# A change to a kernel

A Trainium2 kernel in Tile. Each change is traced through the code before it is run; then its result is given, and at the end why.

## The inputs

From the reference program:

~~~python
D_MODEL = 1024
BATCH = 1
SEQ = 128
DEPTH = 2
DEC_BATCH = 1
DEC_SEQ = 256
PAST_LEN = 128
GRID_W = 64
HEAD_DIM = 64
HY_CH = 256
NA_HEADS = 6
GQA_Q_HEADS = 6
GQA_KV_HEADS = 2
MIX_WIDTH = HY_CH + NA_HEADS * HEAD_DIM + GQA_Q_HEADS * HEAD_DIM
IN_WIDTH = 3 * HY_CH + 3 * NA_HEADS * HEAD_DIM + (GQA_Q_HEADS + 2 * GQA_KV_HEADS) * HEAD_DIM
D_FF = 2816
N_ADA = 9
SHORT_CONV = 3
HY_BANDS = 16
HY_EMB = 1 + 2 * HY_BANDS
HY_FILT_W = 64
HY_DECAY_TARGET = 1e-2
HY_FAST_PCT = 0.3
HY_SLOW_PCT = 1.5
NA_ROWS = 8
NA_COLS = 16
NA_QCOLS = 16
NA_KCOLS = 32
GQA_WINDOW = 128
BLK = 128
ROPE_BASE = 10000.0
EPS = 1e-6
NEG_INF = -1e30
kernel_name = "hymba_style_hyena_natten_swa_diffusion_step"
~~~

The reference program's inputs, by name, type and shape:

~~~text
x_prompt: float32 [1, 128, 1024]
x_sample: float32 [1, 256, 1024]
cache_na_k: float32 [1, 2, 128, 6, 64]
cache_na_v: float32 [1, 2, 128, 6, 64]
cache_gqa_k: float32 [1, 2, 128, 2, 64]
cache_gqa_v: float32 [1, 2, 128, 2, 64]
c: float32 [1, 1024]
c_ctx: float32 [1024]
ada_w: float32 [2, 1024, 9216]
ada_b: float32 [2, 9216]
norm_g: float32 [2, 3, 1024]
ffn_w1: float32 [2, 2, 1024, 2816]
ffn_w3: float32 [2, 2, 1024, 2816]
ffn_w2: float32 [2, 2, 2816, 1024]
w_in: float32 [2, 1024, 2560]
w_out: float32 [2, 1024, 1024]
hy_conv_w: float32 [2, 3, 768]
hy_conv_b: float32 [2, 768]
hy_filt_w1: float32 [2, 33, 64]
hy_filt_b1: float32 [2, 64]
hy_filt_w2: float32 [2, 64, 64]
hy_filt_b2: float32 [2, 64]
hy_filt_w3: float32 [2, 64, 512]
hy_freq: float32 [2, 2, 64]
hy_skip: float32 [2, 256]
na_q_g: float32 [2, 64]
na_k_g: float32 [2, 64]
na_rpb: float32 [2, 6, 15, 31]
gqa_q_g: float32 [2, 64]
gqa_k_g: float32 [2, 64]
gqa_sink: float32 [2, 6]
~~~

## The kernel

This version passes the check below. Parts that the changes do not touch are left out, as marked.

~~~python
import math
import numpy as np
import concourse.bass as bass
from concourse import mybir
F32 = mybir.dt.float32
F32R = mybir.dt.float32r
I32 = mybir.dt.int32
BF16 = mybir.dt.bfloat16
AF = mybir.ActivationFunctionType
ALU = mybir.AluOpType
P = 128
D = 1024
KD = D // P
NCTX = 128
NLAT = 256
NT = NCTX + NLAT
DEPTH = 2
D_FF = 2816
MF = D_FF // P
MG = 3
W2CUT = ((0, 8), (8, 15), (15, 22))
NRAW = 4
NTP = 50
# ... lines 24 to 38 stand in the diff
LATE0 = 1
PAIRD = True
LDEL = 2
HDVE = (1, 3, 5, 7)
NADA = 9
HD = 64
NH = 6
HY = 256
# ... lines 47 to 54 left out
for _name, _w in (
    ("ada_b", DEPTH * NADA * KD), ("norm_g", DEPTH * 3 * KD), ("conv_w", DEPTH * 3 * 6), ("conv_b", DEPTH * 6),
    ("skip", DEPTH * 2), ("naq", DEPTH), ("nak", DEPTH), ("fb", 2), ("freq", 2), ("fscale", 3), ("sel", 4),
# ... lines 58 to 68 left out
def _build(ctx, tc, nc, A):
    cst = ctx.enter_context(tc.tile_pool(name="cst", bufs=1))
    rawp = ctx.enter_context(tc.tile_pool(name="rawp", bufs=NRAW))
    hip = ctx.enter_context(tc.tile_pool(name="hip", bufs=NSPL))
    lop = ctx.enter_context(tc.tile_pool(name="lop", bufs=NSPL))
    adap = ctx.enter_context(tc.tile_pool(name="adap", bufs=NADAB))
    tp = ctx.enter_context(tc.tile_pool(name="tp", bufs=NTP))
    ptp = ctx.enter_context(tc.tile_pool(name="ptp", bufs=1))
    smp = ctx.enter_context(tc.tile_pool(name="smp", bufs=16))
    psp = ctx.enter_context(tc.tile_pool(name="psp", bufs=4, space=bass.MemoryType.PSUM))
    ctx.enter_context(tc.manual_schedule())
    V, S, T = nc.vector, nc.scalar, nc.tensor
    def tt(name, dt=F32, w=388):
        return tp.tile([P, w], dt, tag="t", name=name)
    def ps(name, tag="b"):
        return psp.tile([P, 512], F32, tag=tag, name=name)
    def sm(name, w=64, dt=F32):
        t = smp.tile([P, 64], dt, tag="s", name=name)
        return t[:, :w]
    def load(src, dst):
        nc.sync.dma_start(out=dst, in_=src)
        return dst
    side = load
    def order2(nk, n, flip):
        if flip:
            return [(k, i) for i in range(n) for k in range(nk)]
        return [(k, i) for k in range(nk) for i in range(n)]
    xT = [cst.tile([P, NT], F32, name=f"xT{j}") for j in range(KD)]
    cb = cst.tile([P, 2, D], F32, name="cb")
    ct = cb[:, 0, :KD * 32].rearrange("p (k o) -> p k o", o=32)
    sml = cst.tile([P, NSM], F32, name="sml")
    ident = cst.tile([P, P], F32, name="ident")
    kft = [None, cst.tile([P, 6, HY], F32, name="kft1")]
    def small(name, i, n=1):
        o = SM[name][0] + i
        return sml[:, o:o + n]
    mod = [cst.tile([P, NADA, KD, 2], F32, name=f"mod{l}") for l in range(DEPTH)]
    gsc = [cst.tile([P, 3, KD, 2], F32, name=f"gsc{l}") for l in range(DEPTH)]
    gb0 = cst.tile([P, KD], F32, name="gb0")
    junk = cst.tile([P, D], BF16, name="junk")
    mh = [cst.tile([P, 386], F32R, name=f"mh{k}") for k in range(KD)]
    ml = [cst.tile([P, 386], F32R, name=f"ml{k}") for k in range(KD)]
    accq = cst.tile([P, NT], F32, name="accq")
    ones = cst.tile([P, P], F32, name="ones")
    V.memset(ones, 1.0)
    def split(src, hi, lo):
        S.activation(hi, src, AF.Copy)
        V.tensor_tensor(lo, src, hi.bitcast(F32), op=ALU.subtract)
    jobs = []
    for l in range(DEPTH):
        for f in range(2):
            jobs += [(A["w13a"][l, f, k], 2 * MG * P) for k in range(KD)]
            jobs += [(A["w13"][l, f, m, q], KD * P) for m in range(MF - MG) for q in range(2)]
            for j in range(KD):
                jobs += [(A["w2"][l, f, j, :, a * P:b * P], (b - a) * P) for a, b in W2CUT]
            if f == 0:
                for g in (0, 1, 2, 3, 6, 5, 4):
                    if g == 6:
# ... lines 127 to 134 stand in the diff
    def issue(upto):
        while state["dma"] < min(upto, len(jobs)):
            src, n = jobs[state["dma"]]
            raw = rawp.tile([P, 1024], F32, tag="raw", name="raw")
            load(src, raw[:, :n])
            raws[state["dma"]] = raw
            state["dma"] += 1
    def ahead(upto=None):
        lim = state["cur"] + AHEAD if upto is None else upto
        while state["split"] < min(lim, len(jobs)):
            c = state["split"]
            issue(c + 1)
            raw, n = raws.pop(c), jobs[c][1]
            hi = hip.tile([P, 1024], F32R, tag="hi", name="whi")
            lo = lop.tile([P, 1024], F32R, tag="lo", name="wlo")
            split(raw[:, :n], hi[:, :n], lo[:, :n])
            splits[c] = hi, lo
            state["split"] += 1
            issue(c + NRAW)
    def get():
        b = state["cur"]
        ahead(b + 1)
        state["cur"] += 1
        return splits.pop(b)
    adaq = []
    def ada_load():
        if pend:
            u = pend.pop()
            w = adap.tile([P, D], F32, tag="ada", name="adaw")
            load(A["ada"][u], w)
            adaq.append((u, w))
    def ada_half(l, p, j, v, w):
        i, kind = divmod(p, 3)
        if kind == 1:
            dst, scale = gsc[l][:, i, j, v:v + 1], small("norm_g", (l * 3 + i) * KD + j)
        else:
            dst, scale = mod[l][:, p, j, v:v + 1], 0.5 if p in (2, 8) else 1.0
        V.tensor_tensor_reduce(
            out=junk, in0=w, in1=cb[:, v, :], scale=scale, scalar=small("ada_b", (l * NADA + p) * KD + j),
            op0=ALU.mult, op1=ALU.add, accum_out=dst,
        )
    def ada_tables(l):
        for p in (2, 8):
            t = small("ada_b", (l * NADA + p) * KD, KD)
# ... lines 179 to 188 left out
        V.tensor_tensor(t, t, g.to_broadcast([P, n, 2]), op=ALU.add)
# ... lines 190 to 208 left out
    def ada_tick(rate):
        credit[0] += 2 * rate
        while credit[0] >= 1.0:
            credit[0] -= 1.0
            ada_next()
    def need(l, p, j):
        while (l, p, j) not in done:
            ada_next()
    firsts = {}
    def chunk_load(c):
        a, b = CHUNK[c]
        n = (b - a) * P
        firsts[c] = [[tt("adw", w=NT) for _ in range(2)] for _ in range(KD)]
        for k in range(KD):
            for q in range(2):
                load(A["ada0"][q, k, :, a * P:b * P], firsts[c][k][q][:, :n])
    adm = {}
    def chunk_rows(c):
# ... lines 227 to 233 left out
        rows = tt("adr", w=NT)
        S.activation(rows[:, :n], pm[:, :n], AF.Copy)
        adm[c] = pm, rows
    def chunk_cols(c):
        a, b = CHUNK[c]
        n = b - a
        pm, rows = adm.pop(c)
# ... lines 241 to 250 left out
        done.update((0, p, j) for p in range(2) for j in range(a, b))
    def mm3(out, a, b, start, stop):
        (ah, al), (bh, bl) = a, b
        T.matmul(out, ah, bh, start=start, stop=False)
        T.matmul(out, ah, bl, start=False, stop=False)
        T.matmul(out, al, bh, start=False, stop=stop)
# ... lines 257 to 260 left out
        V.tensor_scalar(a, ss, inv, EPS, op0=ALU.mult, op1=ALU.add)
        V.tensor_scalar(r.bitcast(I32), a.bitcast(I32), 1, None, op0=ALU.logical_shift_right)
        G.tensor_scalar(r.bitcast(I32), r.bitcast(I32), -1.0, float(0x5F3759DF), op0=ALU.mult, op1=ALU.add)
        for _ in range(3):
# ... lines 265 to 269 left out
    def square_chunk(j):
        acc = accq
        sq = acc if j == 0 else tt("sq", w=NT)
        S.activation(sq, xT[j], AF.Square)
        if j:
            V.tensor_tensor(acc, acc, sq, op=ALU.add)
# ... lines 276 to 292 left out
    def stats2(r, dg=None):
        dg = spread_r(r) if dg is None else dg
        pr = ps("pr")
        T.matmul(pr[:, :NT], ones, dg, start=True, stop=True)
        R = tt("R", w=NT)
# ... lines 298 to 305 left out
    def explicit(l, i, R, ks):
        hs = [tt("h", w=NT) for _ in ks]
# ... lines 308 to 320 left out
    def update(l, p, j, py):
        need(l, p, j)
        for v, a, b in SEG:
            V.scalar_tensor_tensor(
                xT[j][:, a:b], py[:, a:b], mod[l][:, p, j, v:v + 1], xT[j][:, a:b], op0=ALU.mult, op1=ALU.add
            )
    def ffn(l, f, first, after):
# ... lines 328 to 337 left out
        PP = [ps(f"up{n}", "ab"[n % 2]) for n in range(2 * MG)]
        hk = []
        for k in range(KD):
            if first and k:
                first(k)
            hi, lo = get()
# ... lines 344 to 357 left out
            elif k == STAT[f][1]:
                R = stats2(rs)
# ... lines 360 to 387 left out
        for m in range(MG, MF):
            PQ = [ps(f"up{q}", "ab"[q]) for q in range(2)]
# ... lines 390 to 392 left out
            if m == MG:
                W = [get(), get()]
                for k in range(KD):
# ... lines 396 to 398 left out
                    if not first and 8 + k in HPLAN[f]:
                        hk += explicit(l, i, R, HPLAN[f][8 + k])
                    if PAIRD and k == LATE0:
                        late(0, PP[0], PP[1])
                ahead()
                if PAIRD or first:
                    late(m, *PQ)
                    continue
            else:
                for q in range(2):
                    W = get()
                    for k in range(KD):
                        up(q, W, k)
                    ahead()
                    if q == 0:
                        ada_tick(rate[0])
            t1 = tt("t1", w=NT)
            S.activation(t1, PQ[0][:, :NT], AF.Silu)
            V.tensor_tensor(t1, PQ[1][:, :NT], t1, op=ALU.mult)
            finish(m, t1)
            if m > MG:
                ada_tick(rate[0])
# ... lines 421 to 424 left out
        for j in range(KD):
            py = ps("dn", "a")
            for a, b in W2CUT:
                hi, lo = get()
                for k in range(a, b):
                    s = slice((k - a) * P, (k - a + 1) * P)
                    mm3(py[:, :NT], (hi[:, s], lo[:, s]), G[k], k == 0, k == MF - 1)
                if b < MF or j < DLATE:
                    ahead()
                    if b < MF and j < KD - 1:
                        ada_tick(rate[1])
            update(l, 2 if f == 0 else 8, j, py)
            after(j)
# ... lines 438 to 446 stand in the diff
        V.tensor_scalar(kq, arg, 1.0 / (2.0 * math.pi), MAGIC, op0=ALU.mult, op1=ALU.add)
        V.tensor_scalar(kq, kq, MAGIC, None, op0=ALU.subtract)
        c1 = 6.28125
        c2 = float(np.float32(0.0019350051879882812))
        c3 = 2.0 * math.pi - c1 - c2
# ... lines 452 to 458 stand in the diff
            self.feats = load(A["feats"], tt("feats", w=NT)[:33])
            load(A["sml"], sml)
            self.fw2 = load(A["fw2"], tt("fw2", w=HD))
        def load_b(self):
            self.w3 = [load(A["fw3"][:, i * HY:(i + 1) * HY], tt("w3", w=HY)) for i in range(2)]
        def load_c(self):
# ... lines 465 to 494 stand in the diff
            pt = [ps("taps") for _ in range(DEPTH)]
            rows = [slice(l * HD, (l + 1) * HD) for l in range(DEPTH)]
            c = slice(t * P, (t + 1) * P)
            for i in range(2):
                for l in range(DEPTH):
# ... lines 500 to 547 stand in the diff
        def work(budget):
            for g in list(bg):
                if budget <= 0:
                    return
                try:
                    budget -= next(g)
                except StopIteration:
                    bg.remove(g)
        def drain(g):
            while g in bg:
                try:
                    next(g)
                except StopIteration:
                    bg.remove(g)
        X = {}
        def loads():
            X["dft"] = dft = [tt(f"dft{i}", w=384 if i == 0 else HY) for i in range(7)]
            side(A["dft0"], dft[0])
            for i in range(6):
                side(A["dft1"][:, i], dft[1 + i])
        def loads2():
            X["nakg"] = side(A["rows"][l, :, 518:], tt("nakg", w=NT))
# ... lines 570 to 574 left out
        def loads3():
            X["gqg0"] = side(A["rows"][l, :, :384], tt("gqg0", w=NT))
            X["gqg1"] = side(A["rows"][l, :, 384:518], tt("gqg1", w=P + 6))
# ... lines 578 to 583 left out
        nq8 = sm("nq8", 1)
        V.tensor_scalar(nq8, small("naq", l), 0.125, None, op0=ALU.mult)
        uc, tm = {}, {}
        def conv(n):
# ... lines 588 to 590 left out
            for v, a, e in SEG:
                S.activation(
# ... lines 593 to 595 left out
            w3 = [small("conv_w", (l * 3 + q) * 6 + n) for q in range(3)]
            V.tensor_scalar(o[:, 1:386], up[:, 0:385], w3[0], small("conv_b", l * 6 + n), op0=ALU.mult, op1=ALU.add)
            for q in (1, 2):
                V.scalar_tensor_tensor(o[:, 1:386], up[:, q:q + 385], w3[q], o[:, 1:386], op0=ALU.mult, op1=ALU.add)
# ... lines 600 to 602 left out
        for grp in range(2):
            for i in range(3):
                pu[grp * 3 + i] = ps(f"hy{i}", "ab"[grp])
            for kb in range(4):
                hi, lo = get()
                for kk, i in order2(2, 3, kb == 3):
                    k = kb * 2 + kk
                    s = slice(kk * 384 + i * P, kk * 384 + (i + 1) * P)
                    mm3(pu[grp * 3 + i][:, :386], (hi[:, s], lo[:, s]), (mh[k], ml[k]), k == 0, k == KD - 1)
                ahead()
                if (grp, kb) == (0, HYS[0]):
                    rs = stats1()
                if (grp, kb) == (0, 3):
                    dg = spread_r(rs)
                ada_tick(MIXRATE[l][grp])
                if (grp, kb) == (1, HYS[1]):
                    R = stats2(rs, dg)
                if grp == 1 and kb > HYS[1]:
                    n = KD // (3 - HYS[1]) if HYS[1] != 0 else 3
                    c = kb - HYS[1] - 1
                    hn = explicit(l, 1, R, range(n * c, min(n * c + n, KD)))
                    settle(hk)
                    hk = hn
                    tm[c] = deferred(pu[c], R, "hyt")
        Y = [[None, None] for _ in range(KD)]
        def emit_y(t, src):
            Y[t] = [tt(f"yh{t}", F32R, NT), tt(f"yl{t}", F32R, NT)]
            split(src, *Y[t])
        def conv_bg():
            settle(hk)
            yield 1.0
            for n in [n for n in range(6) if n not in tm]:
                tm[n] = deferred(pu[n], R, "hyt")
                yield 0.55
            for n in range(6):
                conv(n)
                yield 1.2
# ... lines 640 to 665 stand in the diff
            nh = n // HD
            ss = sm("ss", 3 * nh)
            for t in range(3):
                q2 = tt("q2", w=NT)
                S.activation(q2[:, :n], pts[t][:, lo:lo + n], AF.Square)
                V.tensor_reduce(
                    ss[:, t * nh:(t + 1) * nh], heads(q2[:, :n]), axis=mybir.AxisListType.X, op=ALU.add
                )
            return rsqrt(ss, 3 * nh, 1.0 / HD)
        def scaled(dst, src, r, t, n):
            nh = n // HD
            V.tensor_tensor(
                heads(dst), heads(src),
                r[:, t * nh:(t + 1) * nh].rearrange("p (h o) -> p h o", o=1).to_broadcast([P, nh, HD]), op=ALU.mult,
            )
        def turn(srcs, i, name):
            pt = ps(name)
            for t in range(3):
                T.transpose(pt[:, t * P:(t + 1) * P], srcs[t][:, i * P:(i + 1) * P], ident)
            return pt
        def na_post(pts, isk):
# ... lines 687 to 695 left out
            for i in range(3):
                pt = turn(pts, i, "qkt")
                if isk:
                    S.activation(X["kTN0"][:, i * P:(i + 1) * P], pt[:, :P], AF.Copy, scale=small("nak", l))
                    S.activation(X["kTN"][i][:, P:], pt[:, P:NT], AF.Copy, scale=small("nak", l))
                else:
                    S.activation(X["qTN"][i], pt[:, :NT], AF.Copy, scale=nq8)
            if isk:
                kg = tt("kg", w=NT)
# ... lines 705 to 711 stand in the diff
            K1, K2 = kft[l][:, 0:3], kft[l][:, 3:6]
# ... lines 713 to 719 stand in the diff
                S.activation(zT[t], pz[:, :HY], AF.Copy)
# ... lines 721 to 727 stand in the diff
                else:
                    f = slice((ft - 1) * P, ft * P)
                    for n, mat in enumerate((Cl, Sl)):
                        for t in range(2):
                            T.matmul(
                                pre[:, n * HY:(n + 1) * HY], mat[t][:, f], zT[1 + t], start=(t == 0), stop=(t == 1)
                            )
                zr, zi = pre[:, :HY], pre[:, HY:]
                a, b, c, d = tt("ya", w=HY), tt("yb", w=HY), tt("yc", w=HY), tt("yd", w=HY)
                V.tensor_tensor(a, zr, K1[:, ft], op=ALU.mult)
                V.tensor_tensor(b, zi, K2[:, ft], op=ALU.mult)
                V.tensor_tensor(c, zi, K1[:, ft], op=ALU.mult)
                V.tensor_tensor(d, zr, K2[:, ft], op=ALU.mult)
                if ft < 2:
                    V.tensor_tensor(c[0:1], zi[0:1], K2[0:1, ft], op=ALU.mult)
                    V.memset(b[0:1], 0.0)
                    V.memset(d[0:1], 0.0)
                V.tensor_tensor(a, a, b, op=ALU.add)
                V.tensor_tensor(c, c, d, op=ALU.subtract)
                Yf.append((a, c))
                yield 2.0
# ... lines 749 to 755 stand in the diff
                    T.matmul(pc[:, P:NT], Yf[1 + f][0][:, cs], Cl[f], start=(f == 0), stop=False)
                    T.matmul(pc[:, P:NT], Yf[1 + f][1][:, cs], SiL[f], start=False, stop=(f == 1))
                y = tt("yhy", w=NT)
                for v, a, b in SEG:
                    zz = slice(1 + v + a, 1 + v + b)
                    V.scalar_tensor_tensor(
                        y[:, a:b], z[c][:, zz], small("skip", l * 2 + c), pc[:, a:b], op0=ALU.mult, op1=ALU.add
                    )
# ... lines 764 to 771 stand in the diff
        def hyena():
            yield from conv_bg()
# ... lines 774 to 783 stand in the diff
            pass
        def unit(kind, i, qi):
            u = Unit()
            u.kind, u.i, u.qi, u.n = kind, i, qi, 2 - qi
            return u
        def un_bias(u):
# ... lines 790 to 792 left out
                u.mask = [X["gmask"][u.qi]] * 2
        def un_norm(u):
            nm, n = u.nm, u.n
            sums, rec = nm[:, 4:4 + 2 * n], nm[:, 12:12 + 2 * n]
            if u.kind == "G":
                V.tensor_tensor(sums, sums, nm[:, 8:8 + 2 * n], op=ALU.add)
# ... lines 799 to 805 stand in the diff
                q, k0, k1 = X["qTN"][i], X["kTN0"][:, i * P:(i + 1) * P], X["kTN"][i]
            else:
                q, k0, k1 = X["qTG"][i], X["kTG0"], X["kTG"]
            u.sc = [ps("sc0"), ps("sc1")]
            o = [slice(e * HD, (e + 1) * HD) for e in range(2)]
            qs = slice((1 + u.qi) * P, (2 + u.qi) * P)
            for e in range(2):
                T.matmul(u.sc[e][:, :NT], q[o[e], qs], k1[o[e]], start=True, stop=True)
            if n == 2:
                for e in range(2):
                    T.matmul(u.sc[e][:, NT:512], q[o[e], 0:P], k0[o[e]], start=True, stop=True)
            nm = u.nm = sm("nm", 16)
            pr2 = tt("pr2", w=2 * P) if n == 2 else None
            u.pr = [[(tt("pr0", w=NT), NT)] for e in range(2)]
            if n == 2:
                for e in range(2):
                    u.pr[e].append((pr2[:, e * P:(e + 1) * P], P))
            for e in range(2):
                V.tensor_tensor_reduce(
                    out=u.pr[e][0][0], in0=u.sc[e][:, :NT], in1=u.mask[e], scale=-1.0, scalar=3.0e38, op0=ALU.add,
                    op1=ALU.min, accum_out=nm[:, e * n:e * n + 1],
                )
                if n == 2:
                    V.tensor_reduce(
                        nm[:, 2 * e + 1:2 * e + 2], u.sc[e][:, NT:512], axis=mybir.AxisListType.X, op=ALU.max,
# ... lines 831 to 835 left out
        def un_exp(u):
            nm, n = u.nm, u.n
            if n == 2:
                for e in range(2):
                    S.activation(
                        u.pr[e][1][0], u.sc[e][:, NT:512], AF.Exp, bias=nm[:, 2 * e + 1:2 * e + 2],
                        accum_out=nm[:, 5 + 2 * e:6 + 2 * e],
                    )
            for e in range(2):
                pr = u.pr[e][0][0]
                S.activation(
                    pr, pr, AF.Exp, scale=-1.0, bias=nm[:, e * n:e * n + 1], accum_out=nm[:, 4 + e * n:5 + e * n]
                )
            if u.kind == "G":
                S.activation(nm[:, 8:8 + 2 * n], nm[:, 8:8 + 2 * n], AF.Exp)
        pts2 = {}
        def un_turn(u):
            if u.qi == 0:
# ... lines 854 to 860 stand in the diff
                    T.transpose(pp[:, NT:512], u.pr[e][1][0], ident)
                w = NT if u.qi else 512
                o = e * 896 + u.qi * 512
                S.activation(PT[:, o:o + w], pp[:, :w], AF.Copy)
        def un_pv(u):
            i = u.i
            PT = pts2.pop((u.kind, i))
            py = ps("py", "a")
            vs = []
# ... lines 870 to 875 stand in the diff
                    vs.append(
                        [X["vG"][:, c], X["vcG"][:, c]]
                        + [X["vG"][:, t * P + e * HD:t * P + (e + 1) * HD] for t in (1, 2)]
                    )
            for e in range(2):
                T.matmul(py[e * HD:(e + 1) * HD, :P], vs[e][0], PT[:, e * 896 + NT:e * 896 + 512], start=True, stop=True)
            for n in range(3):
                for e in range(2):
                    T.matmul(
                        py[e * HD:(e + 1) * HD, P:NT].rearrange("p (a c) -> p a c", a=2), vs[e][1 + n],
                        PT[:, e * 768:e * 768 + 1024].rearrange("p (a c) -> p a c", a=2)[
# ... lines 887 to 891 left out
        hs = [unit(kind, i, qi) for kind in "NG" for i in range(3) for qi in range(2)]
        slot_n = [0]
        def slot():
            s = slot_n[0]
            slot_n[0] += 1
            if s == 0:
                un_bias(hs[0])
                un_bias(hs[1])
            if s + 2 < len(hs):
                un_bias(hs[s + 2])
            if s < len(hs):
                un_score(hs[s])
            if 0 <= s - 1 < len(hs):
                un_norm(hs[s - 1])
            if 0 <= s - 3 < len(hs) and hs[s - 3].qi:
                un_pv(hs[s - 3])
            if 0 <= s - 2 < len(hs):
# ... lines 909 to 916 stand in the diff
            n = nh * HD
            a = tt("ra", w=NT)
            b = tt("rb", w=NT)
            V.tensor_tensor(heads(a[:, :n]), heads(src), tab[:, 0:1].to_broadcast([P, nh, HD]), op=ALU.mult)
            sv = src.rearrange("p (h f s q) -> p h f s q", f=2, s=2, q=16)
            bv = b[:, :n].rearrange("p (h f s q) -> p h f s q", f=2, s=2, q=16)
            tv = tab[:, 1].rearrange("p (o f s q) -> p o f s q", o=1, f=2, s=2)
            for s in range(2):
                V.tensor_tensor(
                    bv[:, :, :, s], sv[:, :, :, 1 - s], tv[:, :, :, s].to_broadcast([P, nh, 2, 16]), op=ALU.mult
                )
            V.tensor_tensor(a[:, :n], a[:, :n], b[:, :n], op=ALU.add)
            return a
        qr, kr = {}, {}
        def gq_post(pts):
            r = normalise(pts, 0, 384)
            yield 1.6
            yield 0.05
            for t in range(3):
                scaled(pts[t], pts[t], r, t, 384)
                V.tensor_tensor(pts[t], pts[t], X["gqg0"], op=ALU.mult)
                yield 0.95
                if t:
                    qr[t] = rot(pts[t], 6, t)
                    yield 1.5
                else:
                    qr[t] = pts[t]
            yield 0.05
            X["qTG"] = [tt(f"qTG{i}", w=NT) for i in range(3)]
            for i in range(3):
                S.activation(X["qTG"][i], turn(qr, i, "gt")[:, :NT], AF.Copy, scale=0.125)
            yield 0.1
        def gk_post(pts):
            r = normalise(pts, 0, P)
            vG = X["vG"] = tt("vG", w=NT)
            for t in range(3):
                S.activation(vG[:, t * P:(t + 1) * P], pts[t][:, P:256], AF.Copy)
            nsnk = sm("nsnk", 18)
            snk = X["gqg1"][:, P:P + 6].rearrange("p (e i) -> p i e", e=2)
            V.tensor_scalar(nsnk[:, 0:6].rearrange("p (i e) -> p i e", e=2), snk, -1.0, None, op0=ALU.mult)
            V.tensor_copy(
                nsnk[:, 6:18].rearrange("p (m c) -> p m c", c=2),
                nsnk[:, 0:6].rearrange("p (m o) -> p m o", o=1).to_broadcast([P, 6, 2]),
# ... lines 960 to 970 left out
                yield 0.8
            nc.gpsimd.dma_start(out=A["o_gk"][l], in_=pts[0][:, :P])
            nc.gpsimd.dma_start(out=A["o_gv"][l], in_=vG[:, :P])
            yield 0.05
            pt = turn(kr, 0, "gk")
# ... lines 976 to 1032 stand in the diff
            S.activation(
                h[:, a:b], h[:, a:b], AF.Identity, scale=gsc[0][:, 0, j, v:v + 1], bias=mod[0][:, 0, j, v:v + 1]
            )
        split(h, mh[j][:, :NT], ml[j][:, :NT])
    xr = {}
    def start_x(c, R):
# ... lines 1039 to 1095 stand in the diff
            for v in range(2):
                S.activation(cb[:, v], cb[:, v], AF.Silu)
    def into(l, i):
        def run(j):
            need(l, 3 * i + 1, j)
            need(l, 3 * i, j)
            square_chunk(j)
            prep_chunk(l, i, j)
        return run
    def out(j):
        load(xT[j], A["o_x"][:, j])
# ... lines 1107 to 1110 left out
def _shape_constants():
    c = {}
    c["ident"] = np.eye(P, dtype=np.float32)
    feats = np.zeros((33, NT), np.float32)
    decay = np.zeros((P, 3, HY), np.float32)
    dft0 = np.zeros((P, 3 * P), np.float32)
    dft1 = np.zeros((P, 6, NLAT), np.float32)
    fscale = np.zeros((P, 3), np.float32)
    max_decay = math.log(1e-2) / 0.3
    min_decay = math.log(1e-2) / 1.5
    deltas = np.abs(np.linspace(min_decay, max_decay, HY, dtype=np.float32))
    bands = np.linspace(1e-4, 15, 16, dtype=np.float32)
    for L, c0 in ((NCTX, 0), (NLAT, NCTX)):
# ... lines 1124 to 1127 left out
        feats[:, c0:c0 + L] = f.T
        dec = np.exp((-t[:, None] * deltas).astype(np.float64))
        n = np.arange(L)
        th = 2.0 * np.pi * ((n[:, None] * n[None, :]) % (2 * L)) / (2 * L)
        C, Sn = np.cos(th), np.sin(th)
        Sf = Sn.copy()
        Sf[:, 0] = np.where(n % 2 == 0, 1.0, -1.0)
        Si = Sf.T
# ... lines 1136 to 1166 left out
def _na_indices():
    rows, cols = NLAT // 64, 64
    q = np.arange(NLAT)
    qr, qc = q // cols, q % cols
    lo = np.clip(qc - 8, 0, cols - 16)
# ... lines 1172 to 1176 left out
def _layout(I):
    f32 = np.float32
    a, fscale = _shape_constants()
# ... lines 1180 to 1183 left out
    X = np.concatenate([np.asarray(I["x_prompt"][0]), np.asarray(I["x_sample"][0])], 0)
# ... lines 1185 to 1204 left out
    row, col = np.arange(P)[:, None], np.arange(4)[None]
    put("sel", ((row // 64 == col // 2) & (row % 32 == col % 2)).astype(f32))
    a["sml"] = sml
    rows = np.concatenate(
# ... lines 1209 to 1217 left out
    ct = np.zeros((P, KD, 32), f32)
# ... lines 1219 to 1256 left out
def kernel(**inputs):
# ... lines 1258 to 1262 left out
    A = {}
    for name, arr in arrays.items():
        A[name] = nc.dram_tensor(name, arr.shape, mybir.dt.from_np(arr.dtype), kind="ExternalInput").ap()
    for name, shape in OUTS.items():
        A[name] = nc.dram_tensor(name, shape, F32, kind="ExternalOutput").ap()
    with tile.TileContext(nc) as tc:
        build(tc, A)
    res = run_bass_kernel_spmd(nc, [arrays], core_ids=[0]).results[0]
    X = np.asarray(res["o_x"]).transpose(1, 0, 2).reshape(D, NT).T
# ... lines 1272 to 1279 left out
~~~

## The check

Each version is built for the chip and then run in the instruction-level simulator with its race detector on. The run must end, and the outputs must be finite and agree with the reference within bounds. A version can fail by a data race, a semaphore race, a deadlock, NaN or inf, wrong values, a read of memory that it has not written, or a refusal by the build. The simulator fills memory that was never written with NaN and refuses most reads of bytes that still belong to an earlier tile. Tile gives a tile its slot at its first write; tiles of one tag take their slots in the order in which the code first writes them, while other ready work may be reordered; a deadlock over slots is found when the kernel is built.

## Change 1, to the kernel above

~~~diff
--- before.py
+++ after.py
@@ -24,15 +24,12 @@
 NSPL = 4
 AHEAD = 3
 NADAB = 3
-RATE = ((0.76, 0.635), (0.63, 0.515), (0.69, 0.66), (0.065, 0))
-MIXRATE = ((0.75, 0, 0, 0), (0.45, 0, 0, 0))
-BUD = (1.55, 3.3, 1.3)
-SLOTADA = (6, 0.3, 0.0)
+RATE = ((0.8, 0.72), (0.63, 0.515), (0.69, 0.66), (0.065, 0))
+MIXRATE = ((0.75, 0, 0.5), (0.3, 0, 0.3))
+BUD = (2.0, 3.0, 1.9)
 CHUNK = ((0, 3), (3, 6), (6, 8))
-TAGS = (True, False, True)
 GA = 2
 DLATE = 8
-WLATE = False
 HYS = (1, 0)
 STAT = ((0, 2), (2, 4))
 HPLAN = ({4: (0, 1), 5: (2, 3), 6: (4, 5), 7: (6, 7)}, {4: (0, 1), 5: (2, 3), 6: (4, 5), 7: (6, 7)})
@@ -127,8 +124,8 @@
                         jobs += [(A["wkv"][l, :, k * 1024:(k + 1) * 1024], 1024) for k in range(2)]
                     else:
                         jobs += [(A["win"][l, g, :, k * 768:(k + 1) * 768], 768) for k in range(4)]
-                for g in range(2):
-                    jobs += [(A["woa"][l, g, :, k * 768:(k + 1) * 768], 768) for k in (1, 2, 3, 0)]
+                for g, k in ((0, 1), (0, 2), (0, 3), (1, 1), (1, 2), (1, 3), (0, 0), (1, 0)):
+                    jobs.append((A["woa"][l, g, :, k * 768:(k + 1) * 768], 768))
                 jobs += [(A["wob"][l, :, k * 1024:(k + 1) * 1024], 1024) for k in range(2)]
     state = {"dma": 0, "split": 0, "cur": 0}
     raws, splits = {}, {}
@@ -438,9 +435,7 @@
             ahead()
             if j < KD - 2:
                 ada_tick(rate[1])
-    def sin_layer(pin, i, out):
-        fb = sm("fbm", 1)
-        V.tensor_tensor(fb, small("fb", i), small("freq", i), op=ALU.mult)
+    def sin_arg(pin, i, fb):
         arg = tt("arg", w=NT)
         S.activation(arg, pin, AF.Identity, scale=small("freq", i), bias=fb)
         kq = tt("kq", w=NT)
@@ -452,7 +447,7 @@
         for c in (c1, c2, c3):
             V.scalar_tensor_tensor(arg, kq, -c, arg, op0=ALU.mult, op1=ALU.add)
         V.tensor_scalar(arg, arg, PI_IN, -PI_IN, op0=ALU.min, op1=ALU.max)
-        S.activation(out, arg, AF.Sin)
+        return arg
     class Filters:
         def load_a(self):
             self.fw1 = load(A["fw1"], tt("fw1", w=P)[:33])
@@ -465,30 +460,33 @@
             decay = rawp.tile([P, 1024], F32, tag="raw", name="decay")
             load(A["decay"], decay[:, :3 * HY].rearrange("p (t c) -> p t c", t=3))
             self.decay = [decay[:, t * HY:(t + 1) * HY] for t in range(3)]
-            dftl = rawp.tile([P, 1024], F32, tag="raw", name="dftl")
-            load(A["dft1"][:, 0:4], dftl.rearrange("p (i c) -> p i c", i=4))
-            self.dftl = dftl
             self.dft0 = load(A["dft0"][:, 0:2 * P], tt("dft0", w=2 * P))
+            self.dftl = [load(A["dft1"][:, i], tt("dftl", w=HY)) for i in range(4)]
         def first(self):
+            S.activation(junk[:, 0:1], ones[:, 0:1], AF.Sin)
             p1 = ps("f1")
             T.matmul(p1[:, :NT], self.fw1, self.feats, start=True, stop=True)
-            self.h1 = tt("h1", w=NT)
-            sin_layer(p1[:, :NT], 0, self.h1)
+            self.fb = sm("fbm", 2)
+            V.tensor_tensor(self.fb, small("fb", 0, 2), small("freq", 0, 2), op=ALU.mult)
+            self.arg = sin_arg(p1[:, :NT], 0, self.fb[:, 0:1])
         def second(self):
+            h1 = tt("h1", w=NT)
+            S.activation(h1, self.arg, AF.Sin)
             p2 = ps("f2")
             for l in range(DEPTH):
                 r = slice(l * HD, (l + 1) * HD)
-                T.matmul(p2[r, :NT], self.fw2[r], self.h1[r], start=True, stop=True)
-            self.h2 = tt("h2", w=NT)
+                T.matmul(p2[r, :NT], self.fw2[r], h1[r], start=True, stop=True)
             self.p2 = p2
-        def second_sin(self):
-            sin_layer(self.p2[:, :NT], 1, self.h2)
             self.wsd = [tt("wsd", w=HY) for _ in range(2)]
             V.tensor_tensor(self.wsd[0], self.w3[0], self.w3[1], op=ALU.add)
             V.tensor_tensor(self.wsd[1], self.w3[1], self.w3[0], op=ALU.subtract)
+        def third(self):
+            self.arg = sin_arg(self.p2[:, :NT], 1, self.fb[:, 1:2])
+        def fourth(self):
+            self.h2 = tt("h2", w=NT)
+            S.activation(self.h2, self.arg, AF.Sin)
+            self.sd = []
         def taps(self, t):
-            if t == 0:
-                self.sd = []
             S2 = adap.tile([P, D], F32, tag="ada", name="taps")
             S2 = S2.rearrange("p (i l c) -> p i l c", i=2, l=DEPTH)
             self.sd.append(S2)
@@ -500,48 +498,38 @@
                     T.matmul(
                         pt[l][:, i * HY:(i + 1) * HY], self.h2[rows[l], c], self.wsd[i][rows[l]], start=True, stop=True
                     )
-            dec = self.decay[t].rearrange("p (o c) -> p o c", o=1)
             for l in range(DEPTH):
-                V.tensor_tensor(
-                    S2[:, :, l], pt[l].rearrange("p (i c) -> p i c", i=2), dec.to_broadcast([P, 2, HY]), op=ALU.mult
-                )
+                for i in range(2):
+                    V.tensor_tensor(S2[:, i, l], pt[l][:, i * HY:(i + 1) * HY], self.decay[t], op=ALU.mult)
             if t < 2:
                 p0 = [ps("tap0") for _ in range(DEPTH)]
                 for l in range(DEPTH):
-                    T.matmul(p0[l][0:1, :HY], self.h2[rows[l], t * P:t * P + 1], self.w3[0][rows[l]], start=True, stop=True)
-                for l in range(DEPTH):
-                    V.tensor_tensor(S2[0:1, 0, l], p0[l][0:1, :HY], self.decay[t][0:1], op=ALU.mult)
-                    V.scalar_tensor_tensor(
-                        S2[0:1, 1, l], p0[l][0:1, :HY], -1.0, self.decay[t][0:1], op0=ALU.mult, op1=ALU.mult
-                    )
-        def spectrum(self, ft):
-            if ft == 0:
-                kft[0] = ptp.tile([P, 1792], F32, tag="PT", name="kft0")[:, :6 * HY].rearrange("p (i c) -> p i c", i=6)
-            f = 0 if ft == 0 else ft - 1
-            fs = slice(f * P, (f + 1) * P)
-            if ft == 0:
-                C, Sn = [[(self.dft0[:, i * P:(i + 1) * P], 0)] for i in range(2)]
-            else:
-                C, Sn = [
-                    [(self.dftl[:, (2 * i + t) * HY:(2 * i + t + 1) * HY], 1 + t) for t in range(2)] for i in range(2)
-                ]
-            sc = small("fscale", ft)
-            for mats, which, row in ((C, 0, False), (Sn, 1, False), (Sn, 0, True)):
-                if row and ft == 2:
-                    continue
-                p = ps("kf")
-                o = p[0:1] if row else p
-                for n, (mat, t) in enumerate(mats):
                     T.matmul(
-                        o, mat[:, 0:1] if row else mat[:, fs],
-                        self.sd[t][:, which].rearrange("p l c -> p (l c)"),
-                        start=(n == 0), stop=(n == len(mats) - 1),
+                        p0[l][0:1, :HY], self.h2[rows[l], t * P:t * P + 1], self.w3[0][rows[l]], start=True, stop=True
                     )
                 for l in range(DEPTH):
-                    d = kft[l][:, (0 if which == 0 and not row else 3) + ft]
-                    S.activation(
-                        d[0:1] if row else d, o[:, l * HY:(l + 1) * HY], AF.Copy, scale=sc[0:1] if row else sc
-                    )
+                    for i in range(2):
+                        S.activation(S2[0:1, i, l], p0[l][0:1, :HY], AF.Copy, scale=-1.0 if i else 1.0)
+        def spectrum(self, ft, part):
+            if kft[0] is None:
+                kft[0] = ptp.tile([P, 1792], F32, tag="PT", name="kft0")[:, :6 * HY].rearrange("p (i c) -> p i c", i=6)
+            which, row = ((0, False), (1, False), (0, True))[part]
+            q = 1 if part else 0
+            if ft == 0:
+                mats = [(self.dft0[:, q * P:(q + 1) * P], 0)]
+            else:
+                mats = [(self.dftl[2 * q + t][:, (ft - 1) * P:ft * P], 1 + t) for t in range(2)]
+            sc = small("fscale", ft)
+            p = ps("kf")
+            o = p[0:1] if row else p
+            for n, (mat, t) in enumerate(mats):
+                T.matmul(
+                    o, mat[:, 0:1] if row else mat, self.sd[t][:, which].rearrange("p l c -> p (l c)"),
+                    start=(n == 0), stop=(n == len(mats) - 1),
+                )
+            for l in range(DEPTH):
+                d = kft[l][:, 3 * q + ft]
+                S.activation(d[0:1] if row else d, o[:, l * HY:(l + 1) * HY], AF.Copy, scale=sc[0:1] if row else sc)
     filters = Filters()
     def mixer(l, after):
         bg = []
@@ -640,26 +628,38 @@
             for c in range(2):
                 V.tensor_tensor(uc[c][:, 1:386], uc[c][:, 1:386], uc[2 + c][:, 1:386], op=ALU.mult)
             yield 0.95
-        def project(n, kper, mid):
-            pt = [ps(f"pj{t}", "a") for t in range(3)]
-            for kb in range(KD // kper):
+        class Project:
+            def __init__(self, n, kper):
+                self.n, self.kper, self.kb = n, kper, 0
+                self.pt = [ps(f"pj{t}", "a") for t in range(3)]
+            def step(self):
+                n, kper, kb = self.n, self.kper, self.kb
                 hi, lo = get()
                 for kk, t in order2(kper, 3, kb == KD // kper - 1):
                     k = kb * kper + kk
                     s = slice(kk * n, (kk + 1) * n)
                     c = slice(t * P, (t + 1) * P)
-                    mm3(pt[t][:, :n], (mh[k][:, c], ml[k][:, c]), (hi[:, s], lo[:, s]), k == 0, k == KD - 1)
+                    mm3(
+                        self.pt[t][:, :n], (mh[k][:, c], ml[k][:, c]), (hi[:, s], lo[:, s]), k == 0, k == KD - 1
+                    )
                 ahead()
-                ada_tick(MIXRATE[l][2])
+                self.kb += 1
+            def out(self):
+                res = []
+                for t in range(3):
+                    o = tt("pj", w=NT)
+                    S.activation(o[:, :self.n], self.pt[t][:, :self.n], AF.Copy)
+                    res.append(o)
+                return res
+        def project(n, kper, budget):
+            pr = Project(n, kper)
+            for kb in range(KD // kper):
+                pr.step()
                 if kb < KD // kper - 1:
-                    mid(kb)
-            out = []
-            for t in range(3):
-                o = tt("pj", w=NT)
-                S.activation(o[:, :n], pt[t][:, :n], AF.Copy)
-                out.append(o)
-            mid(KD // kper - 1)
-            return out
+                    work(budget)
+            res = pr.out()
+            work(budget)
+            return res
         def heads(ap):
             return ap.rearrange("p (h d) -> p h d", d=HD)
         def normalise(pts, lo, n):
@@ -705,7 +705,7 @@
                 V.tensor_tensor(kg, pts[0], X["nakg"], op=ALU.mult)
                 nc.gpsimd.dma_start(out=A["o_nk"][l], in_=kg)
             yield 0.5
-        spare = ["a"]
+        spare = ["b"]
         def fft():
             Cc, Sc, SiC = (X["dft"][0][:, i * P:(i + 1) * P] for i in range(3))
             Cl, Sl, SiL = X["dft"][1:3], X["dft"][3:5], X["dft"][5:7]
@@ -713,7 +713,7 @@
             z, x0 = [uc[0], uc[1]], [uc[4], uc[5]]
             zT = [tt(f"zT{t}", w=HY) for t in range(3)]
             for t in range(3):
-                pz = ps("pz", spare[0] if TAGS[0] else "b")
+                pz = ps("pz", spare[0])
                 for c in range(2):
                     o = 1 if t == 0 else 2 + t * P
                     T.transpose(pz[:, c * P:(c + 1) * P], z[c][:, o:o + P], ident)
@@ -721,7 +721,7 @@
             yield 0.1
             Yf = []
             for ft in range(3):
-                pre = ps("zf", spare[0] if TAGS[1] else "b")
+                pre = ps("zf", spare[0])
                 if ft == 0:
                     T.matmul(pre[:, :HY], Cc, zT[0], start=True, stop=True)
                     T.matmul(pre[:, HY:], Sc, zT[0], start=True, stop=True)
@@ -749,7 +749,7 @@
             yield 0.1
             for c in range(2):
                 cs = slice(c * P, (c + 1) * P)
-                pc = ps("cv", spare[0] if TAGS[1] else "b")
+                pc = ps("cv", spare[0])
                 T.matmul(pc[:, :P], Yf[0][0][:, cs], Cc, start=True, stop=False)
                 T.matmul(pc[:, :P], Yf[0][1][:, cs], SiC, start=False, stop=True)
                 for f in range(2):
@@ -764,8 +764,6 @@
                     V.tensor_tensor(y[:, a:b], y[:, a:b], x0[c][:, zz], op=ALU.mult)
                 emit_y(c, y)
                 yield 1.8
-        def whole(kb):
-            work(BUD[0])
         def add(g, first=False):
             bg.insert(0, g) if first else bg.append(g)
             return g
@@ -774,10 +772,10 @@
             yield 0.05
             yield from fft()
         hy_it = add(hyena())
-        pq = project(384, 2, whole)
+        pq = project(384, 2, BUD[0])
         q_it = add(na_post(pq, False), True)
         loads2()
-        pk = project(384, 2, whole)
+        pk = project(384, 2, BUD[0])
         k_it = add(na_post(pk, True), True)
         loads3()
         class Unit:
@@ -799,7 +797,7 @@
             V.reciprocal(rec, sums)
             for e in range(2):
                 for c, (pr, w) in enumerate(u.pr[e]):
-                    V.tensor_scalar(pr[:, :w], pr[:, :w], rec[:, e * n + c:e * n + c + 1], None, op0=ALU.mult)
+                    nc.gpsimd.tensor_scalar(pr[:, :w], pr[:, :w], rec[:, e * n + c:e * n + c + 1], None, op0=ALU.mult)
         def un_score(u):
             i, n = u.i, u.n
             if u.kind == "N":
@@ -854,7 +852,7 @@
                 pts2[u.kind, u.i] = ptp.tile([P, 1792], F32, tag="PT", name="PT")
             PT = pts2[u.kind, u.i]
             for e in range(2):
-                pp = ps(f"pp{e}", spare[0] if TAGS[2] else "b")
+                pp = ps(f"pp{e}")
                 for kk in range(3):
                     T.transpose(pp[:, kk * P:(kk + 1) * P], u.pr[e][0][0][:, kk * P:(kk + 1) * P], ident)
                 if u.n == 2:
@@ -870,6 +868,7 @@
             for e in range(2):
                 if u.kind == "N":
                     c = slice((2 * i + e) * HD, (2 * i + e + 1) * HD)
+                    vN = X["vN"]
                     vs.append([vN[0][:, c], X["vcN"][:, c], vN[1][:, c], vN[2][:, c]])
                 else:
                     c = slice(e * HD, (e + 1) * HD)
@@ -909,8 +908,6 @@
                 un_turn(hs[s - 2])
             if s < len(hs):
                 un_exp(hs[s])
-            if s >= SLOTADA[0]:
-                ada_tick(SLOTADA[1 + l])
             work(BUD[2])
         def rot(src, nh, t):
             tab = X["rope"][:, t - 1]
@@ -976,57 +973,73 @@
             S.activation(X["kTG0"], pt[:, :P], AF.Copy)
             S.activation(X["kTG"][:, P:], pt[:, P:NT], AF.Copy)
             yield 0.1
-        pkv = project(256, 4, lambda kb: work(BUD[1]))
+        pkv = project(256, 4, BUD[1])
         gk_it = add(gk_post(pkv), True)
-        pg = project(384, 2, whole)
-        gq_it = add(gq_post(pg))
-        vN = project(384, 2, whole)
-        nc.gpsimd.dma_start(out=A["o_nv"][l], in_=vN[0])
+        pg = project(384, 2, BUD[0])
+        gq_it = add(gq_post(pg), True)
+        held = {}
+        def piece(po, g, k):
+            kb, kk = divmod(k, 2)
+            if (g, kb) not in held:
+                held[g, kb] = get()
+            hi, lo = held[g, kb]
+            for i in range(3):
+                s = slice(kk * 384 + i * P, kk * 384 + (i + 1) * P)
+                mm3(po[i][:, :NT], (hi[:, s], lo[:, s]), Y[k], k == 2, k == 1)
+            if kk:
+                del held[g, kb]
+            ahead(state["cur"] + min(AHEAD, NSPL - len(held)))
         drain(q_it)
         drain(k_it)
-        drain(hy_it)
-        def wout_block(po, n, kb, kper, run=True):
-            hi, lo = get()
-            nb = KD // kper
-            for kk, i in order2(kper, n, kb == nb - 1):
-                k = ((kb + 1) % 4 if n == 3 else kb) * kper + kk
-                s = slice(kk * n * P + i * P, kk * n * P + (i + 1) * P)
-                mm3(
-                    po[i][:, :NT], (hi[:, s], lo[:, s]), Y[k], kb == 0 and kk == 0, kb == nb - 1 and kk == kper - 1
-                )
-            if run or not WLATE:
-                ahead()
-        while slot_n[0] < 6:
+        pv = Project(384, 2)
+        for s in range(4):
             slot()
+            pv.step()
+        X["vN"] = pv.out()
+        nc.gpsimd.dma_start(out=A["o_nv"][l], in_=X["vN"][0])
+        po = [[ps(f"po{i}", "a") for i in range(3)]]
+        slot()
+        piece(po[0], 0, 2)
+        slot()
         drain(gk_it)
         drain(gq_it)
-        for _ in range(2):
+        for k in (3, 4, 5):
             slot()
-        spare[0] = "b"
-        po = [ps(f"po{i}", "a") for i in range(3)]
-        wout_block(po, 3, 0, 2)
-        while slot_n[0] < len(hs):
+            piece(po[0], 0, k)
             slot()
-        wout_block(po, 3, 1, 2)
-        while slot_n[0] < len(hs) + 3:
-            slot()
-        wout_block(po, 3, 2, 2)
-        wout_block(po, 3, 3, 2, False)
-        for i in range(3):
-            update(l, 5, i, po[i])
-            after(i)
+        slot()
+        piece(po[0], 0, 6)
+        slot()
+        spare[0] = "a"
+        po.append([ps(f"po{i}", "b") for i in range(3)])
+        piece(po[1], 1, 2)
+        slot()
+        for g, k in ((1, 3), (0, 7), (1, 4), (1, 5), (1, 6), (1, 7)):
+            piece(po[g], g, k)
+            work(BUD[2])
+            ada_tick(MIXRATE[l][2])
+        drain(hy_it)
+        for g in range(2):
+            for k in range(2):
+                piece(po[g], g, k)
+            for i in range(3):
+                update(l, 5, 3 * g + i, po[g][i])
+                after(3 * g + i)
+        po = [ps(f"po{i}", "ab"[i]) for i in range(2)]
+        for kb in range(2):
+            hi, lo = get()
+            for kk, i in order2(4, 2, kb == 1):
+                k = kb * 4 + kk
+                s = slice((kk * 2 + i) * P, (kk * 2 + i + 1) * P)
+                mm3(po[i][:, :NT], (hi[:, s], lo[:, s]), Y[k], k == 0, k == KD - 1)
+            if kb == 0:
+                ahead()
+                ada_tick(MIXRATE[l][2])
+        for i in range(2):
+            update(l, 5, 6 + i, po[i])
+            after(6 + i)
             if i == 0:
                 ahead()
-        for g, n, kper in ((1, 3, 2), (2, 2, 4)):
-            po = [ps(f"po{i}", "b" if g == 1 else "ab"[i]) for i in range(n)]
-            for kb in range(KD // kper):
-                wout_block(po, n, kb, kper, kb < KD // kper - 1)
-                ada_tick(MIXRATE[l][3])
-            for i in range(n):
-                update(l, 5, 3 * g + i, po[i])
-                after(3 * g + i)
-                if i == 0:
-                    ahead()
     def start_h(j):
         h = xr[j]
         for v, a, b in SEG:
@@ -1039,57 +1052,62 @@
         xr[c] = tt("xr", w=NT)
         V.tensor_tensor(xr[c], xT[c], R, op=ALU.mult)
     def start(j, mid=False):
+        F = filters
         if mid:
             if j in (1, 4):
                 chunk_rows((j + 2) // 3)
             return
         if j == 0:
-            F = filters
             F.load_a()
-            for c in range(KD // 2):
+            F.load_b()
+            for c in range(KD):
                 load(A["xT"][:, c], xT[c])
-            F.load_b()
-            for c in range(KD // 2, KD):
-                load(A["xT"][:, c], xT[c])
+            load(A["ct"], ct)
+            load(A["ident"], ident)
             F.load_c()
-            load(A["ident"], ident)
-            load(A["ct"], ct)
             chunk_load(0)
             issue(2)
             F.first()
-            for c in range(3):
+            for c in range(4):
                 square_chunk(c)
             F.second()
-            F.second_sin()
-            for c in range(3, KD):
+            square_chunk(4)
+            F.third()
+            for c in range(5, KD):
                 square_chunk(c)
+            F.fourth()
             S.activation(ct[:, :, 0:2], ct[:, :, 0:2], AF.Silu)
+            F.taps(0)
             r = stats1()
-            for t in range(3):
-                F.taps(t)
+            F.taps(1)
+            F.taps(2)
+            chunk_load(1)
             ada_tables(0)
-            chunk_load(1)
-            F.spectrum(0)
+            F.spectrum(0, 0)
+            F.spectrum(0, 1)
+            F.spectrum(0, 2)
             R = stats2(r)
-            start_x(0, R)
             ahead(1)
-            F.spectrum(1)
-            start_x(1, R)
             chunk_rows(0)
-            F.spectrum(2)
+            for c in range(3):
+                start_x(c, R)
+            F.spectrum(1, 0)
             chunk_cols(0)
+            F.spectrum(1, 1)
             start_h(0)
             start_h(1)
             ahead(2)
-            issue(3)
+            issue(4)
             chunk_load(2)
-            for c in range(2, KD):
+            for c in range(3, KD):
                 start_x(c, R)
             return
         if j in (2, 5):
             chunk_cols((j + 1) // 3)
         if j + 1 < KD:
             start_h(j + 1)
+        if j < 4:
+            F.spectrum(*((1, 2), (2, 0), (2, 1))[j - 1])
         if j == 6:
             load(A["crow"], cb)
         elif j == 7:
~~~

### Trace

1. Hunks in order.
   - Constants: RATE, MIXRATE and BUD change; TAGS, WLATE and SLOTADA go.
   - Jobs: the woa order is interleaved over g.
   - Filters: `sin_layer` becomes `sin_arg` plus separate Sin calls. `dftl` moves from one raw slot to four "t" tiles. `fbm` becomes 2 wide. Row 0 of S2 is copied by ScalarE, and `spectrum` is split into parts.
   - Mixer: `Project` and `project`; `spare` starts at "b"; all fft PSUM tiles use `spare[0]`; pp is always "b".
   - Probability scaling moves to GpSimd; vN moves to `X["vN"]`.
   - The tail is rewritten with `piece` and `held`, and `drain(hy_it)` moves behind all slots.
   - `start`: filter work is reordered, with three spectrum parts spread over j = 1..3.

2. Do the weight jobs match the gets? First uses in the pieces are (0,k=2), (0,4), (0,6), (1,2), (1,4), (1,6), (0,0), (1,0), so kb runs 01, 02, 03, 11, 12, 13, 00, 10. That is the new jobs list, and wob follows. The orders agree.

3. Can `held` overrun the hi/lo pools (NSPL = 4)? At piece (1,2), (0,3) and (1,1) are held. `ahead(state["cur"] + min(AHEAD, NSPL - len(held)))` allows 2 more, 4 in all. After (1,3), one is held and 3 are ahead, again 4. Slots come from a free pool, so the older held tile does not block the younger one's slot.

4. Accumulation flags in `piece`: start at k == 2, stop at k == 1. Each group begins with k = 2 and ends with k = 1. po[0] and po[1] sit in separate banks (three "a", three "b"), so the zero regions stay apart.

5. Filter values.
   - `fb` has two columns, `small("fb", 0, 2) * small("freq", 0, 2)`, and column i is used as the bias.
   - Part 0 reads which=0, q=0; part 1 reads which=1, q=1; part 2 reads which=0 as a row with q=1. The destination is `3 * q + ft`, as before.
   - `dftl[2*q+t]` is the former column block.
   - Row 0 drops the decay factor. exp(-t·deltas) at t = 0 is 1 if t starts at 0; that line is left out.
   - The nine calls minus (2,2) are all present: (0,0..2), (1,0), (1,1), then (1,2), (2,0), (2,1).

6. raw and ada slots. decay holds one raw tile and `issue(2)` two more. decay is last read in taps(2), before `ahead(1)` issues up to job 4. The S2 tiles hold the three "ada" slots until start(3), while crow is loaded only at j = 6, so the vectors that ada work needs come later. In ffn, PP holds three "b" banks and kf takes the fourth. kf at j = 1 precedes the chunk_rows call, assuming the mid call follows `first(k)`; that line is left out.

7. GpSimd `tensor_scalar` on pr with pointer rec: both are in SBUF, so the PSUM ban in the Trainium skill's GPSIMD Engine Reference is not touched. Tile supplies the waits.

8. PSUM "a" in the tail: three pv banks during slots 0..3, while the first `un_pv` comes at slot 4. After that come three po banks plus one py, which fits four. "b" in a slot: sc0, sc1, pp0, pp1, exactly four, with sc0 and sc1 released only by `un_exp`, which is behind `un_turn`.

9. Who holds the single PT slot? `ptp` has bufs=1, and `kft[0]` is a tile of tag "PT". Layer 0's fft reads it through `K1, K2 = kft[l][:, 0:3], kft[l][:, 3:6]`, last at ft = 2. The first attention write to a PT tile is `un_turn(hs[0])`, in slot 2. The removed `drain(hy_it)` stood in front of every slot and guaranteed that the read came first. Nothing printed replaces that guarantee; only the work budgets can supply it.

10. How far does hyena get? `work` runs `for g in list(bg)` with one `next(g)` per generator, so one call gives hyena at most one step, whatever its budget. With HYS[1] = 0, tm[0..2] exist already. The hyena steps are:
   - 1: settle
   - 2-4: tm[3..5]
   - 5-10: six convs
   - 11: product
   - 12: the 0.05 yield
   - 13: zT
   - 14, 15, 16: ft = 0, 1, 2

   Step 16 holds the last read of kft0.

11. Work calls before the `un_turn` of slot 2: pq 4, pk 4, pkv 2, pg 4, slot 0 one, slot 1 one. That is 16. (Slot 2's own call comes after its `un_turn`.) So step 16 is reached in time only if none of the sixteen calls runs out of budget before hyena, which is last in bg.

12. Does a call run out? In pg the list is [gk, k, hyena] with budget 2.0, for as long as k lasts. In slot 0 the list is [gq, gk, hyena] with budget 1.9. gq's first yield is 1.6, leaving 0.3. gk has had four steps in pg. Its printed yields are 0.8 in the per-t loop, then 0.05 and 0.1; the earlier ones are in left-out lines. If two yields stand before the loop, as in `gq_post` (1.6 and 0.05), gk's fifth step is a 0.8: 1.9 - 1.6 - 0.8 is below zero and hyena is skipped. With one such yield, slot 0 would pass (0.05), but pg must still fit a gk step and any k step below 2.0 four times. A first gk step above about 1 beside a k step near 0.95 already breaks that. There is no margin for one miss.

13. Could a miss be harmless, with the copy into PT merely waiting while hyena goes on? In slot 2 the ScalarE copy into PT waits for kft0's release. `un_exp` sits behind it on ScalarE, in the written order that `tc.manual_schedule()` keeps. So sc0 and sc1 stay held, and pp0 and pp1 fill the other two "b" banks. The ft = 2 step needs `ps("zf", spare[0])` with spare "b", so it gets no bank. The copy waits for fft, and fft waits for the banks. The cycle is closed, a slot deadlock that the build would find. Layer 1 is free of it, as kft[1] lives in `cst`.

14. The "t" pool stays at 50 while dft (7), uc, zT and Yf now live beside the attention tiles and vN. The exact count depends on left-out lines. It pushes towards the same kind of failure and does not decide it.

15. Weighing. Arithmetic, flags, weight order and operand legality close. The exposed point is the one-slot PT pool shared by kft0 and the first PT tile. Its ordering was given by the drain and now needs sixteen hits out of sixteen work calls, with budgets that the printed costs suggest will be overspent at least once. The forecast is a deadlock over slots. What remains open is the left-out yield costs.

Verdict before the run: it deadlocks (chance of passing: 30 in 100).

### Result

The version deadlocked.

~~~text
DeadlockException: Deadlock detected!
Tile PT_4243 (needed by I-4249, InstActivation from kernel.py::862) is waiting for a slot of tag 'PT' (without tag= or offset=, a tile's tag is its name) of pool 'ptp' (bufs=1); all of that tag's slots are held by kft0_356.
Tile gk_4262 (needed by I-4263, InstMatmult from kernel.py::684) is waiting for a slot of tag 'b' of pool 'psp' (bufs=4); all of that tag's slots are held by pp0_4244, pp1_4250, sc0_4226, sc1_4227.
If the tiles on a line above must be live at the same time, raise bufs= for their tag or give some of them another tag.
  line 1286, in kernel: with tile.TileContext(nc) as tc:
~~~

## Trying a fix

Steps 9 to 13 found this fault. `PT_4243` cannot take the single `ptp` slot because `kft0_356` still has its fft reads ahead; `gk_4262` stands behind the four "b" banks of `pp0_4244`, `pp1_4250`, `sc0_4226` and `sc1_4227`, so `gk_post` is the generator first blocked.

~~~diff
--- before.py
+++ after.py
@@ -992,4 +992,6 @@
         drain(q_it)
         drain(k_it)
+        if l == 0:
+            drain(hy_it)
         pv = Project(384, 2)
         for s in range(4):
~~~

In layer 0 the last read of `kft0` now precedes the first PT tile; layer 1 keeps the new overlap, since its `kft1` lies in `cst`. A second `ptp` slot would cost 7168 more bytes per partition. The drain meets no vN tiles, so its "t" load should stay near that of the passing version. The main risk is layer 1, where dft, uc, zT and Yf share the 50 "t" slots with attention; left-out lines prevent an exact count. Chance of passing: 63 in 100.

The patched version passed the check.

The pass confirms the cause and that layer 1 gets through with 50 "t" slots; the patched version was not run on a chip. The patch cures the fault but orders more than needed: `drain(hy_it)` also finishes the inverse transforms, although the last `kft0` read is at ft = 2. Layer 0 thus gives up all overlap of hyena with the attention slots. A drain stopped after ft = 2 would keep more, and was not tried.

## Why change 1 failed

Two rules decide. By the check's text, tiles of one tag are first written in code order. A slot held by an earlier tile is free only after that tile's last use, and the message shows `kft0_356` holding the slot in that way. In a one-slot pool, every read of the old tile therefore has to be able to finish without the new tile's first write. Before the change, `drain(hy_it)` in front of the first `slot()` ensured this.

On a chip. The build stops while the instructions are being ordered, so no program exists and nothing reaches a chip.

The trace in hindsight. The forecast was right; steps 9 to 13 decided it.

Step 6 is too broad in "The S2 tiles hold the three "ada" slots until start(3)": the S2 tile of t = 0 is last read by `F.spectrum(0, 2)` in `start(0)`, and only the other two are read until `start(3)`. The deadlock does not turn on it.

Step 8 is too broad in "released only by `un_exp`": for units with qi = 1 (n = 1) the printed `un_exp` does not read `u.sc`. It holds for `hs[2]`, the unit in slot 2.

Step 13 named `zf` as the tile without a bank; the message names `gk`, which is asked for ahead of it.

Step 12 rested on left-out yields. The run shows that hyena was late, not which call skipped it.

Step 14's doubt about the "t" pool is settled for layer 1 by the patched version, which keeps `NTP = 50`. In layer 0 the patch takes the overlap away, so that run does not test the change's own load there.

To carry over. When a drain of a background generator is moved later, list every tile that the generator still reads and whose tag may have no free slot when its next tile is first written; a one-slot pool is the plainest case. Those reads must be able to finish without that write. Where only `work` calls carry the generator that far, count its steps against the calls and their budgets.
